# A change to a kernel

A Trainium2 kernel in raw Bass for eight cores. Each change is traced through the code before it is run; then its result is given, and at the end why.

## The inputs

From the reference program:

~~~python
D_MODEL = 1024
BATCH = 4
SEQ = 4096
DEPTH = 1
D_MIX = 2 * D_MODEL
D_POOL = D_MIX // 2
D_MLSTM = D_MIX - D_POOL
POOL_WINDOWS = (2, 4, 8, 16)
N_POOL_GROUPS = len(POOL_WINDOWS)
POOL_GROUP_DIM = D_POOL // N_POOL_GROUPS
N_HEADS = 4
HEAD_DIM = D_MLSTM // N_HEADS
QKV_BLOCK = 4
N_QKV_BLOCKS = D_MLSTM // QKV_BLOCK
CONV_WIDTH = 5
CHUNK = 128
N_DIRS = 2
EPS = 1e-6
NEG_INF = -1e30
def setup_inputs(seed: int = 0) -> dict:
    key = jax.random.key(seed)
    ks = jax.random.split(key, 20)
    nrm = jax.random.normal
    f32 = jnp.float32
    x = nrm(ks[0], (BATCH, SEQ, D_MODEL), f32)
    norm_in_g = 1.0 + 0.1 * nrm(ks[1], (DEPTH, D_MODEL), f32)
    w_in = nrm(ks[2], (DEPTH, D_MODEL, 2 * D_MIX), f32) * D_MODEL ** -0.5
    pool_w = nrm(ks[3], (DEPTH, N_POOL_GROUPS, POOL_GROUP_DIM, POOL_GROUP_DIM), f32) * POOL_GROUP_DIM ** -0.5
    pool_scale = 1.0 + 0.1 * nrm(ks[4], (DEPTH, D_POOL), f32)
    conv_w = nrm(ks[5], (DEPTH, CONV_WIDTH, D_MLSTM), f32) * CONV_WIDTH ** -0.5
    conv_b = 0.01 * nrm(ks[6], (DEPTH, D_MLSTM), f32)
    w_q = nrm(ks[7], (DEPTH, N_QKV_BLOCKS, QKV_BLOCK, QKV_BLOCK), f32) * QKV_BLOCK ** -0.5
    w_k = nrm(ks[8], (DEPTH, N_QKV_BLOCKS, QKV_BLOCK, QKV_BLOCK), f32) * QKV_BLOCK ** -0.5
    w_v = nrm(ks[9], (DEPTH, N_QKV_BLOCKS, QKV_BLOCK, QKV_BLOCK), f32) * QKV_BLOCK ** -0.5
    w_gates = nrm(ks[10], (DEPTH, N_DIRS, 3 * D_MLSTM, 2 * N_HEADS), f32) * (3 * D_MLSTM) ** -0.5
    b_i = 0.1 * nrm(ks[11], (DEPTH, N_DIRS, N_HEADS), f32)
    b_f = jnp.linspace(3.0, 6.0, N_HEADS, dtype=f32) + 0.1 * nrm(ks[12], (DEPTH, N_DIRS, N_HEADS), f32)
    b_gates = jnp.concatenate([b_i, b_f], axis=-1)
    mh_norm_w = 1.0 + 0.1 * nrm(ks[13], (DEPTH, D_MLSTM), f32)
    skip_w = 1.0 + 0.1 * nrm(ks[14], (DEPTH, D_MLSTM), f32)
    w_out = nrm(ks[15], (DEPTH, D_MIX, D_MODEL), f32) * D_MIX ** -0.5
    norm_out_g = 1.0 + 0.1 * nrm(ks[16], (D_MODEL,), f32)
    return {"x": x, "norm_in_g": norm_in_g, "w_in": w_in, "pool_w": pool_w, "pool_scale": pool_scale,
            "conv_w": conv_w, "conv_b": conv_b, "w_q": w_q, "w_k": w_k, "w_v": w_v,
            "w_gates": w_gates, "b_gates": b_gates, "mh_norm_w": mh_norm_w, "skip_w": skip_w,
            "w_out": w_out, "norm_out_g": norm_out_g}
~~~

## The kernel

This version passes the check below. Parts that the changes do not touch are left out, as marked.

~~~python
import numpy as np
import concourse.bass as bass
import concourse.mybir as mybir
from concourse.bass_utils import run_bass_kernel_spmd
F32 = mybir.dt.float32
BF16 = mybir.dt.bfloat16
AF = mybir.ActivationFunctionType
ALU = mybir.AluOpType
D = 1024
SEQ = 4096
NOWN = 2048
EPS = 1e-6
POOL_WINDOWS = (2, 4, 8, 16)
BAND_AT = [0, 130, 262, 398]
BAND_END_AT = [542, 671, 801, 933]
N_BAND = 1072
N_TPE = 9
def merged(*lists):
    placed = []
    for n, elements in enumerate(lists):
        total = sum(w for w, _ in elements) or 1.0
        at = 0.0
        for j, (w, steps) in enumerate(elements):
            placed.append((at / total, n, j, steps))
            at += w
    placed.sort(key=lambda p: p[:3])
    return [s for p in placed for s in p[3]]
def x_list(tiles):
    out = []
    for x in tiles:
        turn = [("xT", x), ("uTd" if x % 2 else "uTa", x)] if x < N_TPE else [("xtr", x)]
        out.append((1.0, ([("xstat", 5)] if x == 5 else []) + [("xn", x)] + ([("xdma", x + 3)] if 5 <= x + 3 < 32 else [])))
        ahead = [("xstat", x + 1)] if x + 1 < 32 and x != 4 else []
        out.append((1.0, turn + ahead + ([("utst", x // 4)] if x % 4 == 3 and x >= 15 else [])))
    return out
def pace(name, i):
    if name == "px":
        return ("mx", 1 + i // 4, 1 + 2 * (i % 4))
    if name == "pz":
        return ("mx", 3 + i // 4, 1 + 2 * (i % 4))
    if name == "mz":
        return ("conv", 7, i)
    return ("U", 0, 28 + i // 4, i % 4)
WO_ROWS = (12, 13, 14, 15, 9, 10, 11, 0, 1, 2, 3)
def paced(steps, names):
    behind = {}
    for name, n in names:
        for i in range(n):
            behind.setdefault(pace(name, i), []).append(("wld", name, i))
    return [s for st in steps for s in [st] + behind.get(st, [])]
def a_list(b):
    out = [(0.0, [("edge", 0)] if b == 0 else [("halo", b)] + ([("edge", 7)] if b == 7 else []))]
    if b == 0:
        for cc in range(8):
            out.append((2.0, [("mx", 0, cc), ("mxh", cc)]))
            if cc >= 1:
                out.append((1.1, [("conv", 0, cc - 1)]))
        out.append((1.1, [("conv", 0, 7)]))
        return out
    for cc in range(8):
        out.append((1.7, [("mx", b, cc)]))
    for cc in range(8):
        out.append((1.1, [("conv", b, cc)]))
    if b >= 4:
        out.append((0.0, [("cst", b)]))
        for cc in range(8):
            out.append((0.25, [("q", b, cc)]))
        out.append((0.0, [("qst", b)]))
    return out
def kv_list(T):
    return [(0.5, ([("ct", T)] if T < 16 else []) + [("vt", T, 0)]), (0.5, [("vt", T, 1), ("va1", T)] + ([("vrst", T)] if T >= 16 else []))]
def scan_list(d, T, kv=()):
    upd = T != (31 if d == 0 else 16)
    out = [(0.6, [("S", 0, T), ("srst", T), ("ctst", T)])] + list(kv) if d == 0 else []
    def u(h):
        return [("U", d, T, h), ("X", d, T, h)] if upd else []
    def cb(h):
        return [("cb", d, T, h)] if upd else []
    def ev(h):
        return [("hf", T, h)] if d == 0 else [("ho", T, h)]
    out.append((0.8, [("B", d, T, 0)]))
    out.append((1.4, [("dn", d, T, 0)] + u(0)))
    out.append((1.4, ev(0) + ev(1) + cb(0) + u(1)))
    out.append((0.8, cb(1) + [("B", d, T, 1)]))
    out.append((1.4, [("dn", d, T, 1)] + u(2)))
    out.append((1.4, ev(2) + ev(3) + cb(2) + u(3)))
    out.append((0.1, cb(3) + ([("hfst", T)] if d == 0 and T < 30 else [])))
    return out
def b_list(b):
    out = [(2.0, ([("ct", T) for T in range(4 * b, 4 * b + 4)] if b >= 4 else []) + [("gate", b), ("gb1", b)]), (3.5, [("gexp", b), ("gln", b)])]
    if b < 4:
        out += [(2.0, [("suf", b)]), (0.8, [("gc", b), ("gz", b)]), (1.0, [("gx", b)])]
        for T in range(4 * b, 4 * b + 4):
            out += kv_list(T)
        out.append((0.8, []))
        for h in range(4):
            out.append((1.0, [("UU", b, h), ("X1", b, h)] + ([("cb", 0, 15, h)] if b == 3 else [])))
        return out
    out += [(0.8, [("gc", b), ("gz", b)]), (1.0, [("gx", b)])]
    out += kv_list(4 * b)
    for T in range(4 * b, 4 * b + 4):
        out += scan_list(0, T, kv_list(T + 1) if T % 4 != 3 else ())
    return out
def px_elements(T):
    return [(1.75, [("px", T, 0)]), (1.75, [("px", T, 1)])]
def bulk_list(p):
    first, second = px_elements(2 * p + 1), px_elements(2 * p) if p >= 8 else []
    if p == 15:
        return first + second + [(1.75, [("mz", p, j)] + ([("wld", "wo2")] if j == 3 else [])) for j in range(4)]
    out = first + [(1.75, [("pz", p + 1, 0)]), (1.75, [("pz", p + 1, 1)])]
    out += [(0.35, [("band", p + 1, 0)]), (1.75, [("pz", p + 1, 2)]), (0.35, [("band", p + 1, 1)]), (1.75, [("pz", p + 1, 3)])]
    if p == 7:
        return out + [(0.35, [("band", 8, 2)]), (0.35, [("band", 8, 3)])]
    out += [(0.0, [("ldu", p - 1)]), (0.35, [("band", p + 1, 2)]), second[0], (0.35, [("band", p + 1, 3)]), second[1]]
    return out + [(1.75, [("mz", p, j)]) for j in range(4)]
LENGTH = {"mx": 1.73, "conv": 1.08, "q": 0.25, "gate": 1.6, "gc": 0.7, "vt": 0.22, "S": 0.45, "B": 0.67, "U": 0.25,
          "px": 1.73, "pz": 1.75, "mz": 1.75, "band": 0.35}
def needs(st):
    if st[0] == "mx":
        b = st[1]
        return [("xtr", min(4 * b + 4, 31))] + ([("vt", 4 * b - 5, 1), ("gate", b - 2)] if b >= 6 else [])
    if st[0] == "conv" and st[1] >= 6:
        return [("S", 0, 4 * st[1] - 5)]
    if st[0] == "q" and st[1] >= 6:
        return [("B", 0, 4 * st[1] - 5, 1)]
    if st[0] == "gate":
        return [("conv", st[1], 7)]
    if st[0] == "ct":
        return [("conv", st[1] // 4, 7)] + ([("U", 0, st[1] - 4, 3)] if st[1] >= 20 else [])
    if st[0] == "S":
        return [("q", st[2] // 4, 7)]
    return []
def scan_blocks(bulk):
    def spread(start, length, elements):
        total, at, out = sum(w for w, _ in elements), 0.0, []
        for w, steps in elements:
            out.append((start + length * at / total, steps))
            at += w
        return out
    scan, gates, fill, tiles = [], [], [], []
    for i in range(4):
        b = 4 + i
        gates += spread(i - 0.25, 0.2, [(1.0, [("ct", 4 * b + n) for n in range(3)] + [("gate", b), ("gb1", b)]), (1.0, [("gexp", b), ("gln", b)]),
                                        (1.0, [("gc", b), ("gz", b)]), (1.0, [("gx", b)])])
        elements = [(0.0, [("ct", 4 * b + 3)])] + kv_list(4 * b)
        for T in range(4 * b, 4 * b + 4):
            elements += scan_list(0, T, kv_list(T + 1) if T % 4 != 3 else ())
        scan += spread(i, 1.0, elements)
        if i < 3:
            fill += spread(i - 0.2, 1.0, a_list(b + 1))
        if i < 2:
            tiles += spread(i - 0.2, 1.0, x_list([x for x in range(4 * b + 9, 4 * b + 13) if x < 32]))
    fill += spread(2.8, 1.2, [(0.0, [("ldu", 14)])] + bulk_list(15)[:4] + bulk[:7])
    del bulk[:7]
    bulk[:0] = bulk_list(15)[4:]
    out, placed, now, pd, bb, state = [], set(("xtr", x) for x in range(25)) | set(("vt", x, 1) for x in range(16)), 0.0, 0.0, 0.0, {}
    placed |= set(("conv", 4, cc) for cc in range(8)) | set(("q", 4, cc) for cc in range(8))
    def ready(st):
        if st[0] == "U":
            return max(pd, state.get(("vt", st[2]), 0.0))
        if st[0] == "B":
            return max(bb, state.get((0, st[2] - 1, 2 * st[3] + 1), 0.0), state.get(("vt", st[2]), 0.0), state.get(("S", st[2]), 0.0))
        if st[0] == "gc":
            return state.get(("gate", st[1]), 0.0)
        if st[0] == "vt":
            return state.get(("gc", st[1] // 4), 0.0)
        return 0.0
    def first(steps):
        return next((st for st in steps if st[0] in LENGTH), None)
    def allowed(steps):
        return all(n in placed for st in steps for n in needs(st))
    while scan or gates or fill or tiles:
        heads = sorted((q[0][0], n) for n, q in enumerate((scan, fill, gates, tiles)) if q and allowed(q[0][1]))
        n = heads[0][1]
        queue = (scan, fill, gates, tiles)[n]
        if n in (0, 2) and first(queue[0][1]) and ready(first(queue[0][1])) > now:
            n = next((m for _, m in heads if m == 1 or m == 0 and n == 2 and not ready(first(scan[0][1]) or ("none",)) > now), n)
        steps = (scan, fill, gates, tiles)[n].pop(0)[1]
        for st in steps:
            if st[0] in LENGTH:
                now = max(now, ready(st)) + LENGTH[st[0]]
            if st[0] == "U":
                pd = now + 1.7
                state[st[1:]] = now + 2.8
            elif st[0] == "B":
                bb = now + 2.4
            elif st[0] == "vt" and st[2] == 1:
                state["vt", st[1]] = now + 2.0
            elif st[0] == "S":
                state["S", st[2]] = now + 1.5
            elif st[0] in ("gate", "gc"):
                state[st] = now + (5.0 if st[0] == "gate" else 2.0)
            placed.add(st)
        out += steps
    return out
def fa_list(T):
    return [(2.5, [("bn", T)]), (2.0, [("rs", T)]), (0.5, [("nm", T)]), (2.5, [("hn", T)]), (0.5, [("sct", T)]),
            (1.5, [("hT", T), ("ymt", T)]), (5.0, [("ym", T)])]
def fb_list(T):
    return [(3.5, [("wo", T, 0), ("oo", T, 0)]), (4.5, [("wo", T, 1), ("oo", T, 1)]), (1.5, [("osq", T)]), (1.0, [("os", T)]),
            (1.0, [("outt", T), ("outst", T)])]
def fold_lists(b):
    if b == 0:
        return [(0.3, [("bdt", i)]) for i in range(32)] + [(0.3, [("fold", cc)]) for cc in range(8)] + [(0.3, [("foldev",)])]
    if b == 1:
        return [(1.5, [("aq", h), ("aqev", h)]) for h in range(2)] + [(0.5, [("ldpw",)])]
    if b == 2:
        return [(1.0, [("pws", g)]) for g in range(4)]
    if b == 3:
        return [(1.0, [("pfold", i)]) for i in range(16)]
    return []
def order():
    steps = [("xdma", x) for x in range(5)] + [("cd", 0), ("xstat", 0), ("cd", 1)]
    for x in range(5):
        steps += [s for _, e in x_list([x]) for s in e] + {0: [("cd", 2)], 1: [("cd", 3)], 2: [("wld", "mx"), ("cd", 4)]}.get(x, [])
    for b in range(5):
        steps += merged(a_list(b), b_list(b - 1) if b > 0 else [], x_list([x for x in range(4 * b + 5, 4 * b + 9) if x < 32]),
                        fold_lists(b))
    bulk = []
    for p in range(14, 6, -1):
        bulk += bulk_list(p)
    steps += scan_blocks(bulk)
    share = sum(w for w, _ in bulk) / 16
    steps = paced(steps, (("px", 8), ("pz", 8), ("mz", 8), ("out", len(WO_ROWS))))
    steps += [("ldx", 30), ("ldx", 29)]
    for T in range(31, 15, -1):
        if T >= 17:
            steps += [("ldc", T - 1), ("ldqv", T - 1)]
        if T == 30:
            steps += [("ldx", 31)]
        if 16 <= T <= 28:
            steps += [("ldx", T)]
        if T == 30:
            steps += [("ldh", 29)]
        if 17 <= T <= 29:
            steps += [("ldh", T - 1)]
        part, w = [], 0.0
        while bulk and (w + bulk[0][0] / 2 <= share * 1.001 or T == 16):
            part.append(bulk.pop(0))
            w += part[-1][0]
        steps += merged(scan_list(1, T) + ([(6.0, [])] if T <= 17 else []), fa_list(T + 1) if T < 31 else [], fb_list(T + 2) if 16 < T < 30 else [], part)
    steps += merged(fa_list(16) + [(3.0, [])], fb_list(18) + fb_list(17)) + [s for _, e in fb_list(16) for s in e]
    return steps
def mm_drain(st):
    kind = st[0]
    return {"xT": ("dve", "uTd") if kind == "xT" and st[1] % 2 else ("act", "uTa"), "mx": ("act", "mx"),
            "conv": ("act", "conv"), "q": ("dve", "q"), "gate": ("dve", "gb1"), "gc": ("act", "gx"), "vt": ("dve", "vt"), "S": ("dve", "SR"), "px": ("act", "px"),
            "pz": ("act", "pz"), "mz": ("act", "mz"), "band": ("dve", "band"), "hT": ("dve", "ymt"), "wo": ("dve", "oo"),
            "aq": ("dve", "aqev"), "pfold": ("act", "pfold")}.get(kind)
class Plan:
    def __init__(self, steps):
        self.steps = steps
        self.nth, self.total = {}, {}
        self.use, self.freed = {}, {"mm": [], "pd": [], "bb": []}
        for st in steps:
            self.total[st[0]] = self.total.get(st[0], 0) + 1
            assert st not in self.nth, st
            self.nth[st] = self.total[st[0]]
            if st[0] == "S":
                self.nth[("SR",) + st[1:]] = self.nth[st]
            kind = st[0]
            if kind == "fold" and st[1] == 0:
                self.take("pd", ("fold",), "dve", ("foldev",))
            elif mm_drain(st):
                engine, drain = mm_drain(st)
                self.take("mm", st, engine, (drain,) + st[1:])
            elif kind == "UU":
                self.take("pd" if st[2] % 2 == 0 else "bb", st, "dve", ("X1",) + st[1:])
            elif kind == "U":
                self.take("pd", st, "dve", ("X",) + st[1:])
            elif kind == "B" and st[1] == 0:
                self.take("bb", st, "act", ("hf", st[2], 2 * st[3] + 1))
            elif kind == "B":
                self.take("bb", st, "dve", ("ho", st[2], 2 * st[3] + 1))
    def take(self, ring, st, engine, drain):
        self.use[st] = len(self.freed[ring])
        self.freed[ring].append((engine, drain))
class Lane:
    def __init__(self, name, eng, sems, plan):
        self.name, self.eng, self.sems, self.plan = name, eng, sems, plan
        self.seen = {}
    def wait_ge(self, sem, n):
        if n > self.seen.get(sem, 0):
            self.eng.wait_ge(self.sems[sem], n)
            self.seen[sem] = n
    def after(self, engine, *step):
        self.wait_ge(engine + "_" + step[0], self.plan.nth[step])
class Sems(dict):
    def __init__(self, nc):
        super().__init__()
        self.nc = nc
    def __missing__(self, name):
        self[name] = self.nc.alloc_semaphore(name="s_" + name)
        return self[name]
class K:
    pass
def bank_free(pe, ring, depth, st):
    u = pe.plan.use[st]
    if u >= depth:
        engine, drain = pe.plan.freed[ring][u - depth]
        pe.after(engine, *drain)
def mm(lane, k, *st):
    return k.MM[lane.plan.use[st] % 4]
def build_program():
    nc = bass.Bass("TRN2", target_bir_lowering=False)
    k = K()
    def din(name, shape, dt=F32):
        return nc.dram_tensor(name, shape, dt, kind="ExternalInput").ap()
    k.xl = din("xl", [SEQ, D])
    k.w_in = din("w_in", [D, 4 * D])
    k.w_pxT = din("w_pxT", [D, D])
    k.w_out = din("w_out", [2 * D, D])
    k.pool_w = din("pool_w", [1024, 256])
    k.w4 = din("w4", [128, 32 * 4])
    k.wg = din("wg", [128, 24 * 16])
    k.small = din("small", [128, 80])
    k.bmask = din("bmask", [128, 128])
    k.bcast = din("bcast", [128, 3 * D])
    k.cst = din("cst", [128, 4 * 128])
    k.ident = din("ident", [128, 128])
    k.bands = din("bands", [128, N_BAND])
    k.out = nc.dram_tensor("out", [NOWN, D], F32, kind="ExternalOutput").ap()
    def dscr(name, shape, dt):
        return nc.dram_tensor(name, shape, dt, kind="Internal").ap()
    k.UT_s = dscr("UT_s", [4, 128, 2, 8, 256], BF16)
    k.UT15_s = dscr("UT15_s", [128, 8, 128], BF16)
    k.C_s = dscr("C_s", [4, 128, 4096], BF16)
    k.Q_s = dscr("Q_s", [4, 128, 4096], BF16)
    k.CT_s = dscr("CT_s", [16, 128, D], BF16)
    k.SR_s = dscr("SR_s", [16, 128, 512], BF16)
    k.VAR_s = dscr("VAR_s", [16, 128, 1028], BF16)
    k.HF_s = dscr("HF_s", [16, 128, D], F32)
    at = [16512]
    def area(size):
        o = at[0]
        at[0] += (size + 31) // 32 * 32
        return o
    def sb(name, shape, dt, offset):
        return nc.alloc_sbuf_tensor_at("sb_" + name, shape, dt, offset=offset)
    def fresh(name, shape, dt):
        n = 1
        for s in shape[1:]:
            n *= s
        return sb(name, shape, dt, area(n * (4 if dt == F32 else 2)))
    o_wmx = area(16384)
    k.WMX = sb("w_mx", [128, 8, D], BF16, o_wmx)
    k.WMZ = sb("w_mz", [128, 8, D], BF16, o_wmx)
    k.WPX = fresh("w_px", [128, 8, D], BF16)
    k.WPZ = fresh("w_pz", [128, 8, D], BF16)
    k.CST = fresh("cst", [128, 3 * 128], F32)
    k.IDB = fresh("idb", [128, 128], BF16)
    k.G_OUT = fresh("g_out", [128, D], F32)
    k.BND = fresh("bnd", [128, N_BAND], BF16)
    k.SM = fresh("sm", [128, 80], F32)
    k.GA = fresh("ga", [128, 16, 8], F32)
    k.GF = fresh("gf", [128, 16, 8], F32)
    k.GD = fresh("gd", [128, 16, 8], F32)
    k.W1 = fresh("w1", [128, 4, 4], F32)
    k.DB = fresh("db", [128, 4], F32)
    k.ZG = fresh("zg", [128, 4, 16], F32)
    k.EX = fresh("ex", [128, 4, 8], F32)
    k.SPL = fresh("spl", [128, 4, 8], F32)
    k.SUF = fresh("suf", [128, 5, 4], F32)
    k.ZW = fresh("zw", [128, 4, 8], F32)
    k.MH = fresh("mh", [128, 4], F32)
    k.SSR = fresh("ssr", [128, 16], F32)
    k.SS = fresh("ss", [128, 8], F32)
    k.DN = fresh("dn", [128, 8], F32)
    k.BS = fresh("bs", [128, 4, 6], F32)
    k.MV = fresh("mv", [128, 4, 2], F32)
    k.RS = fresh("rs", [128, 12], F32)
    k.CS = [fresh(f"cs{h}", [128, 2, 257], F32) for h in range(4)]
    k.ST = [fresh(f"st{i}", [128, 4, 128], BF16) for i in range(2)]
    k.SR = fresh("sr", [128, 4, 128], BF16)
    k.JUNK = fresh("junk", [128, D], BF16)
    o_cb, o_hf = area(4 * 2 * 1056), area(12352)
    k.CB = [[sb(f"cb{i}_{h}", [128, 2, 257], BF16, o_cb + (i * 4 + h) * 1056) for h in range(4)] for i in range(2)]
    k.HF = [sb(f"hf{i}", [128, D], F32, o_hf + i * 4096) for i in range(2)]
    k.VAR = [sb(f"var{i}", [128, 4, 257], BF16, o_hf + 8192 + i * 2080) for i in range(2)]
    k.HF3 = [k.HF[1], k.HF[0], sb("hf3_2", [128, D], F32, o_hf + 8192)]
    k.BDT = sb("bdt", [128, 24, 128], F32, o_cb)
    k.WG = sb("wg", [128, 24, 16], F32, o_cb + 12288)
    k.W4 = sb("w4", [128, 32, 4], F32, o_cb + 13824)
    k.BMASK = sb("bmask", [128, 32, 4], F32, o_cb + 14336)
    k.LS = sb("ls", [128, 128], F32, o_cb + 20288)
    k.PWF = sb("pwf", [128, 8, 256], F32, o_cb)
    k.SCL = sb("scl", [128, D], F32, o_cb + 8192)
    k.PWS = sb("pws", [128, 8, 256], BF16, o_cb + 12288)
    o = area(18944)
    k.G_IN = sb("g_in", [128, D], F32, o)
    k.CD = sb("cd", [128, 40, 128], BF16, o + 4096)
    k.AQ = sb("aq", [128, 8, 128], BF16, o + 14336)
    k.BDV = sb("bdv", [128, 8, 128], BF16, o + 16384)
    k.WF = sb("wf", [128, 16, 16], BF16, o + 18432)
    k.SPZ = [sb(f"spz{i}", [128, 2, 256], BF16, o + i * 1024) for i in range(2)]
    o_gin = o
    k.PX = [sb(f"px{i}", [128, D], BF16, o + 4096 + i * 2048) for i in range(5)]
    k.HN = sb("hn", [128, D], BF16, o + 14336)
    k.CT3 = [sb("ct3_0", [128, D], BF16, o + 16384)]
    o = area(33280)
    k.UT = [sb(f"ut{i}", [128, 8, 528], BF16, o + i * 8448) for i in range(2)]
    k.XT = [sb(f"xt{i}", [128, D], F32, o + 16896 + i * 4096) for i in range(3)]
    k.XN = [sb(f"xn{i}", [128, D], BF16, o + 29184 + i * 2048) for i in range(2)]
    k.WO = sb("w_out", [128, 16, D], BF16, o)
    o = area(16512)
    k.MXT = [sb(f"mxt{i}", [128, 8, 516], BF16, o + i * 8256) for i in range(2)]
    k.UTP = [sb(f"utp{i}", [128, 8, 256], BF16, o + i * 4096) for i in range(2)]
    o_oo2 = o + 8256
    k.TT = sb("tt", [128, 8, 128], F32, o + 12352)
    o = area(16384)
    k.CTB = [sb(f"ctb{i}", [128, 4, 8, 128], BF16, o + i * 8192) for i in range(2)]
    k.SMZ = [sb(f"smz{i}", [128, 8, 256], BF16, o + i * 4096) for i in range(2)]
    k.CT3.append(sb("ct3_1", [128, D], BF16, o_gin + 2048))
    k.C3 = [sb(f"c3_{i}", [128, 8, 128], BF16, o + 8192 + i * 2048) for i in range(3)]
    o = area(16384)
    k.QTB = [sb(f"qtb{i}", [128, 4, 8, 128], BF16, o + i * 8192) for i in range(2)]
    k.Q3 = [sb(f"q3_{i}", [128, 8, 128], BF16, o + 8192 + i * 2048) for i in range(2)]
    k.YM = [sb(f"ym{i}", [128, 8, 128], BF16, o + 12288 + i * 2048) for i in range(2)]
    k.WPXT = sb("w_pxt", [128, 8, D], BF16, o)
    o_yp = o
    o = area(8192)
    k.XT += [sb(f"xt{i}", [128, D], F32, o + (i - 3) * 4096) for i in (3, 4)]
    k.CT = [sb(f"ct{i}", [128, D], BF16, o + i * 2048) for i in range(4)]
    k.OO = [sb(f"oo{i}", [128, D], F32, o + i * 4096) for i in range(2)] + [sb("oo2", [128, D], F32, o_oo2)]
    o = area(8320)
    k.VAF = [sb(f"vaf{i}", [128, 4, 257], BF16, o + i * 2080) for i in range(4)]
    k.VA3 = [sb(f"va3_{i}", [128, 4, 257], BF16, o + 4096 + i * 2080) for i in range(2)]
    k.YPT = [sb(f"ypt{i}", [128, 8, 256], BF16, o_yp + i * 4096) for i in range(2)] + [sb("ypt2", [128, 8, 256], BF16, o)]
    k.MM = [nc.alloc_psum_tensor(f"ps_mm{i}", [128, 512], F32) for i in range(4)]
    k.BB = nc.alloc_psum_tensor("ps_bb", [128, 2, 512], F32)
    k.PD = nc.alloc_psum_tensor("ps_pd", [128, 2, 512], F32)
    k.LF, k.LR, k.ONES = [k.CST[:, i * 128:(i + 1) * 128] for i in range(3)]
    k.CONVB, k.WN, k.SKIP, k.CW, k.GBIAS = k.SM[:, 0:8], k.SM[:, 8:16], k.SM[:, 16:24], k.SM[:, 24:64], k.SM[:, 64:80]
    sems = Sems(nc)
    plan = Plan(order())
    sp_program(Lane("sp", nc.sync, sems, plan), k)
    pool_program(Lane("pool", nc.gpsimd, sems, plan), k)
    act_program(Lane("act", nc.scalar, sems, plan), k)
# ... lines 439 to 443 left out
def nth_of(T, ring):
    return len([t for t in range(16, T + 1) if t % ring == T % ring])
def sp_program(sp, k):
    s, e = sp.sems, sp.eng
    for kind, *a in sp.plan.steps:
# ... lines 449 to 479 left out
        elif kind == "cst":
            b = a[0]
            sp.after("act", "conv", b, 7)
            e.dma_start(out=k.C_s[b - 4, :, :].rearrange("p (t c q) -> p t c q", c=8, q=128),
                        in_=k.CTB[b % 2][:, :, :, :]).then_inc(s[f"cst{b % 2}"], 16)
# ... lines 485 to 489 left out
        elif kind == "ct":
            T = a[0]
            sp.after("act", "conv", T // 4, 7)
            if T < 4:
                sp.after("dve", "xn", 4)
# ... lines 495 to 498 left out
        elif kind == "ctst":
            T = a[0]
            sp.wait_ge(f"ct{T % 4}", 16 * (T // 4 + 1))
            e.dma_start(out=k.CT_s[T - 16, :, :], in_=k.CT[T % 4][:]).then_inc(s[f"ctst{T % 4}"], 16)
        elif kind == "srst":
            T = a[0]
            sp.after("dve", "SR", 0, T)
            e.dma_start(out=k.SR_s[T - 16, :, :].rearrange("p (h t) -> p h t", t=128), in_=k.SR[:, :, :]).then_inc(s["srst"], 16)
        elif kind == "vrst":
            T = a[0]
# ... lines 509 to 512 left out
        elif kind == "hfst":
            T = a[0]
            sp.after("act", "hf", T, 3)
            e.dma_start(out=k.HF_s[T - 16, :, :], in_=k.HF[T % 2][:]).then_inc(s[f"hfst{T % 2}"], 16)
        elif kind == "ldpw":
# ... lines 518 to 520 left out
            e.dma_start(out=k.G_OUT[:], in_=k.bcast[:, D:2 * D]).then_inc(s["c_gout"], 16)
        elif kind == "ldu":
            p = a[0]
            if p >= 13:
                sp.after("pe", "conv", 6, 7)
                sp.after("pe", "gate", 6)
                sp.after("pe", "vt", 27, 1)
                sp.after("pool", "halo", 7)
            if p <= 12:
                sp.after("pe", "pz", p + 2, 3)
                sp.after("pe", "mz", p + 2, 3)
            if p == 7:
                sp.wait_ge("utst1", 16)
                e.dma_start(out=k.UTP[1][:, :, 128:256], in_=k.UT15_s[:, :, :]).then_inc(s["ldu1"], 16)
            else:
                b = p // 2
                sp.wait_ge(f"utst{b % 2}", {4: 32, 5: 48, 6: 64, 7: 80}[b])
                e.dma_start(out=k.UTP[p % 2][:, :, :], in_=k.UT_s[b - 4, :, p % 2, :, :]).then_inc(s[f"ldu{p % 2}"], 16)
        elif kind == "ldc":
            T = a[0]
# ... lines 541 to 549 left out
        elif kind == "ldqv":
            T = a[0]
# ... lines 552 to 569 left out
        elif kind == "ldh":
            T = a[0]
# ... lines 572 to 581 left out
        elif kind == "ldx":
            T = a[0]
# ... lines 584 to 589 left out
            elif T == 29:
                sp.after("pe", "vt", 31, 1)
                sp.after("pe", "gate", 7)
                sp.after("pe", "conv", 7, 7)
            else:
                sp.wait_ge(f"outst{T % 3}", 16 * ldx_nth(T + 3))
            e.dma_start(out=k.OO[T % 3][:], in_=k.xl[T * 128:(T + 1) * 128, :]).then_inc(s[f"ldx{T % 3}"], 16)
        elif kind == "outst":
            T = a[0]
            sp.after("dve", "outt", T)
            e.dma_start(out=k.out[(T - 16) * 128:(T - 15) * 128, :], in_=k.OO[T % 3][:]).then_inc(s[f"outst{T % 3}"], 16)
def ct_free(lane, T):
    if T < 20:
        lane.after("pe", "UU", T // 4 - 1 if T < 16 else 3, 3)
    else:
        lane.after("pe", "U", 0, T - 4, 3)
        lane.wait_ge(f"ctst{T % 4}", 16 * ((T - 4) // 4 - 3))
def c_of(lane, k, T):
    if T == 31:
        lane.after("act", "conv", 7, 7)
        return k.CTB[1][:, 3, :, :]
    lane.wait_ge(f"ldc{T % 3}", 16 * (ldx_nth(T) - (1 if T % 3 == 1 else 0)))
    return k.C3[T % 3]
def qv_of(lane, k, T):
    if T == 31:
        lane.after("dve", "q", 7, 7)
        lane.after("dve", "vt", 31, 1)
        lane.after("pool", "va1", 31)
        lane.after("dve", "SR", 0, 31)
        lane.wait_ge("ct3", 128)
        return k.QTB[1][:, 3, :, :], k.VAR[1], k.CT[3], k.SR
    lane.wait_ge(f"ldqv{T % 2}", 64 * ((31 - T) // 2 + (1 - T % 2)))
    return k.Q3[T % 2], k.VA3[T % 2], k.CT3[T % 2], k.ST[T % 2]
def ldx_nth(T):
    return len([t for t in range(T, 32) if t % 3 == T % 3])
def xt_of(x):
    return x if x in (3, 4) else x % 3
def xt_nth(x):
    return len([t for t in range(x + 1) if xt_of(t) == xt_of(x)])
def wait_turned(lane, x):
    if x < N_TPE:
        lane.after(*(("dve", "uTd", x) if x % 2 else ("act", "uTa", x)))
    else:
        lane.wait_ge(f"tr{x % 2}", 16 * sum(2 if t % 4 == 0 else 1 for t in range(N_TPE + (x - N_TPE) % 2, x + 1, 2)))
def wait_u(lane, x):
    wait_turned(lane, x)
    if x >= 1:
        wait_turned(lane, x - 1)
def pool_program(pool, k):
# ... lines 639 to 646 left out
    for kind, *a in pool.plan.steps:
# ... lines 648 to 663 left out
        elif kind == "edge":
            if a[0] == 0:
                e.memset(k.MXT[0][:, :, 0:2], 0.0).then_inc(s["pool_edge"], 1)
            else:
                pool.after("pe", "conv", 5, 7)
                pool.after("pe", "gate", 5)
                pool.after("pe", "vt", 23, 1)
                e.memset(k.MXT[1][:, :, 514:516], 0.0).then_inc(s["pool_edge"], 1)
        elif kind == "halo":
            b = a[0]
            pool.after("act", "mx", b - 1, 7)
            if b >= 2:
                pool.after("pe", "conv", b - 2, 7)
                pool.after("pe", "gate", b - 2)
                pool.after("pe", "vt", 4 * (b - 2) + 3, 1)
# ... lines 679 to 690 left out
        elif kind == "va1":
            T = a[0]
# ... lines 693 to 704 left out
        elif kind == "wld":
# ... lines 706 to 711 left out
            elif a[0] == "wo2":
                pool.wait_ge("utst1", 80)
                pool.after("pe", "pz", 15, 3)
                pool.after("pe", "mz", 15, 3)
                e.dma_start(out=k.WO[:, 4:9, :], in_=w_out_v[:, 4:9, :], max_dma_last_dim=4096).then_inc(s["c_wo"], 16)
            else:
                name, i = a
                pool.after("pe", *pace(name, i))
                if name == "px":
                    e.dma_start(out=k.WPXT[:, i, :], in_=k.w_pxT[i * 128:(i + 1) * 128, :], max_dma_last_dim=4096).then_inc(s["c_wpxt"], 16)
                elif name == "pz":
                    if i == 0:
                        e.dma_start(out=k.BND[:], in_=k.bands[:, :], max_dma_last_dim=4096).then_inc(s["c_bnd"], 16)
                    e.dma_start(out=k.WPZ[:, i, :], in_=w_in_v[:, i, D:2 * D], max_dma_last_dim=4096).then_inc(s["c_wpz"], 16)
                elif name == "mz":
                    pool.after("pe", "mx", 7, 7)
                    e.dma_start(out=k.WMZ[:, i, :], in_=w_in_v[:, i, 3 * D:4 * D], max_dma_last_dim=4096).then_inc(s["c_wmz"], 16)
# ... lines 729 to 735 left out
        elif kind == "rs":
            T = a[0]
# ... lines 738 to 744 left out
        elif kind == "sct":
            T = a[0]
# ... lines 747 to 751 left out
        elif kind == "ym":
            T = a[0]
# ... lines 754 to 757 left out
            pool.wait_ge("pool_tadd", 32 - T)
            pool.after("act", "mz", p, 3)
            if T <= 29:
                pool.after("pe", "wo", T + 2, 1)
# ... lines 762 to 765 left out
        elif kind == "os":
            T = a[0]
# ... lines 768 to 775 left out
def load_w_mx(pool, k, w_in_v, j):
    pool.eng.dma_start(out=k.WMX[:, :, j * 256:(j + 1) * 256], in_=w_in_v[:, :, 2 * D + j * 256:2 * D + (j + 1) * 256],
                       max_dma_last_dim=4096).then_inc(pool.sems[f"c_wmx{j}"], 16)
def vaf_free(lane, T):
    if 4 <= T < 20:
        lane.after("pe", "UU", T // 4 - 1 if T < 16 else 3, 3)
    elif T >= 20:
        lane.after("pe", "B", 0, T - 4, 1)
        lane.after("pe", "U", 0, T - 4, 3)
def var_free(lane, T):
    if T >= 18:
        lane.wait_ge(f"vrst{T % 2}", 16 * nth_of(T - 2, 2))
    else:
        lane.after("pe", "gc", 3)
        lane.after("pe", "pfold", 15)
def act_program(act, k):
    s, e = act.sems, act.eng
    for kind, *a in act.plan.steps:
# ... lines 794 to 802 left out
        elif kind == "uTa":
# ... lines 804 to 808 left out
            op = e.activation(out=k.UT[b % 2][:, :, i * 128:(i + 1) * 128], in_=src, func=AF.Copy)
            if x >= 4 and i == 0:
                op = e.activation(out=k.UT[(b - 1) % 2][:, :, 512:514], in_=src[:, :, 0:2], func=AF.Copy)
            op.then_inc(s["act_uTa"], 1)
# ... lines 813 to 816 left out
        elif kind == "mx":
            b, cc = a
            act.after("pe", "mx", b, cc)
            if b >= 2:
                act.after("pe", "conv", b - 2, 7)
                act.after("pe", "gate", b - 2)
                act.after("pe", "vt", 4 * (b - 2) + 3, 1)
                act.after("pool", "halo", b - 1)
            n = 510 if b == 7 else 512
            e.activation(out=k.MXT[b % 2][:, cc, 4:4 + n], in_=mm(act, k, kind, *a)[:, 0:n], func=AF.Copy).then_inc(s["act_mx"], 1)
        elif kind == "conv":
            b, cc = a
            act.after("pe", "conv", b, cc)
            act.wait_ge("c_sm", 16)
            if b >= 2:
# ... lines 832 to 846 left out
        elif kind == "gx":
            b = a[0]
            GP = mm(act, k, "gc", b)
# ... lines 850 to 864 left out
        elif kind == "cb":
# ... lines 866 to 871 left out
            act.after("dve", "X", d, T, h)
            if d == 0 and T >= 17:
                act.after("pe", "B", 0, T - 1, h // 2)
            elif d == 0:
# ... lines 876 to 882 left out
        elif kind == "hf":
# ... lines 884 to 889 left out
            e.activation(out=k.HF[T % 2][:, h * 256:(h + 1) * 256], in_=k.BB[:, h % 2, 0:256], func=AF.Copy,
                         scale=k.DN[:, 4 + h:5 + h]).then_inc(s["act_hf"], 1)
        elif kind == "px":
            T, half = a
            act.after("pe", "px", T, half)
            if T >= 27:
                act.after("pe", "conv", 7, 7)
            else:
                act.after("pe", "band", (T + 4) // 2, 3)
            e.activation(out=k.PX[T % 5][:, half * 512:(half + 1) * 512], in_=mm(act, k, kind, *a)[:], func=AF.Copy).then_inc(s["act_px"], 1)
        elif kind == "pz":
            p, j = a
            act.after("pe", "pz", p, j)
            if j >= 2:
                act.after("dve", "band", p, j - 2)
            elif p < 15:
                act.after("dve", "band", p + 1, j + 2)
            e.activation(out=k.SPZ[j % 2][:, :, :], in_=mm(act, k, kind, *a)[:].rearrange("p (c t) -> p c t", t=256),
                         func=AF.Silu).then_inc(s["act_pz"], 1)
        elif kind == "mz":
            p, j = a
            act.after("pe", "mz", p, j)
            if p >= 14:
                act.after("pe", "S", 0, 27)
# ... lines 914 to 924 left out
        elif kind == "hn":
            T = a[0]
# ... lines 927 to 935 left out
        elif kind == "osq":
            T = a[0]
# ... lines 938 to 942 left out
def wait_ut_free(lane, x):
    b = x // 4
    if b == 2:
        lane.after("pe", "mxh", 7)
    elif b > 2:
        lane.after("pe", "mx", b - 2, 7)
    if b >= 5:
        lane.wait_ge(f"utst{b % 2}", {5: 16, 6: 32, 7: 48}[b])
def dve_program(dve, k):
    s, e = dve.sems, dve.eng
    for kind, *a in dve.plan.steps:
# ... lines 954 to 1009 left out
        elif kind == "gz":
            b = a[0]
            GP = mm(dve, k, "gc", b)
# ... lines 1013 to 1050 left out
        elif kind == "S":
            d, T = a
            dve.after("pe", "S", d, T)
            dve.wait_ge("c_cst", 32)
            if d == 0 and T >= 18:
                dve.after("pe", "B", 0, T - 2, 1)
            scores = mm(dve, k, "S", d, T)[:].rearrange("p (h t) -> p h t", t=128)
# ... lines 1058 to 1074 left out
        elif kind == "X":
            d, T, h = a
            dve.after("pe", "U", d, T, h)
            if d == 1 and T == 31:
                dve.after("act", "cb", 0, 30, h)
                op = e.tensor_copy(out=k.CS[h][:, :, :], in_=k.PD[:, :, 0:257])
            else:
                before = T - 1 if d == 0 else T + 1
                dve.after("act", "cb", d, before, h)
                if d == 0 and T == 16:
                    dve.after("dve", "X1", 3, h)
                    scale = 1.0
# ... lines 1087 to 1092 left out
        elif kind == "ho":
            T, h = a
            HF = k.HF3[(31 - T) % 3]
# ... lines 1096 to 1102 left out
        elif kind == "bn":
            T = a[0]
            HF = k.HF3[(31 - T) % 3]
# ... lines 1106 to 1115 left out
        elif kind == "nm":
            T = a[0]
# ... lines 1118 to 1120 left out
        elif kind == "ymt":
            T = a[0]
# ... lines 1123 to 1125 left out
            else:
                dve.after("pe", "vt", 31, 1)
                dve.after("pe", "gate", 7)
                dve.after("pe", "conv", 7, 7)
            e.tensor_tensor(out=k.TT[:, :, :], in0=mm(dve, k, "hT", T).bitcast(BF16).rearrange("p (c q) -> p c q", q=128),
                            in1=k.WN.unsqueeze(2).broadcast_to([128, 8, 128]), op=ALU.mult).then_inc(s["dve_ymt"], 1)
        elif kind == "band":
            p, j = a
            dve.after("pe", "band", p, j)
            dve.after("act", "pz", p, j)
            if p >= 14:
# ... lines 1137 to 1150 left out
        elif kind == "outt":
            T = a[0]
# ... lines 1153 to 1158 left out
def ypt_of(p):
    return (15 - p) % 3
def u_of(lane, k, p):
    if p == 15:
        wait_u(lane, 31)
        return k.UT[1][:, :, 256:512]
    lane.wait_ge(f"ldu{p % 2}", 16 * ((15 - p) // 2 + (1 if p % 2 == 0 else 0)))
    return k.UTP[p % 2]
def pe_program(pe, k):
    s, e = pe.sems, pe.eng
    for st in pe.plan.steps:
        kind, a = st[0], st[1:]
        if st in pe.plan.use and kind not in ("UU", "U", "B"):
            bank_free(pe, "mm", 4, st)
        if kind == "xT":
# ... lines 1174 to 1189 left out
        elif kind == "mx":
# ... lines 1191 to 1198 left out
            op.then_inc(s["pe_mx"], 1)
        elif kind == "conv":
            b, cc = a
            pe.after("act", "mx", b, cc)
# ... lines 1203 to 1214 left out
        elif kind == "q":
            b, cc = a
            pe.after("act", "conv", b, cc)
            pe.after("dve", "aqev", 1)
            e.matmul(mm(pe, k, *st)[:].rearrange("p (t q) -> p t q", q=128), lhsT=k.AQ[:, cc, :], rhs=k.CTB[b % 2][:, :, cc, :],
                     start=True, stop=True).then_inc(s["pe_q"], 1)
        elif kind == "gate":
            b = a[0]
            pe.after("act", "conv", b, 7)
            pe.after("dve", "foldev")
            ps = mm(pe, k, *st)
# ... lines 1226 to 1274 left out
        elif kind == "S":
            d, T = a
            b, i = T // 4, T % 4
            pe.after("act", "conv", b, 7)
            pe.after("dve", "q", b, 7)
            c, q = k.CTB[b % 2][:, i, :, :], k.QTB[b % 2][:, i, :, :]
# ... lines 1281 to 1285 left out
        elif kind == "B":
            d, T, j = a
            b, i = T // 4, T % 4
            bank_free(pe, "bb", 1, st)
            inter = not (d == 1 and T == 31)
            before = T - 1 if d == 0 else T + 1
            if inter:
# ... lines 1293 to 1336 left out
        elif kind == "pfold":
# ... lines 1338 to 1346 left out
            op.then_inc(s["pe_pfold"], 1)
        elif kind == "px":
            T, half = a
            u = u_of(pe, k, T // 2)
# ... lines 1351 to 1355 left out
            op.then_inc(s["pe_px"], 1)
        elif kind in ("pz", "mz"):
            p, j = a
            u = u_of(pe, k, p)
# ... lines 1360 to 1367 left out
            op.then_inc(s["pe_" + kind], 1)
        elif kind == "band":
            p, j = a
            pe.wait_ge("c_bnd", 16)
            pe.after("act", "px", 2 * p - 1, 1)
            ps = mm(pe, k, *st)
            hw = POOL_WINDOWS[j] // 2
            at, end = BAND_AT[j], BAND_END_AT[j]
            for c2 in range(2):
                cc = 2 * j + c2
                o = c2 * 256
                def part(t, lo, hi, col):
                    return e.matmul(ps[:, o + lo:o + hi], lhsT=k.PX[t % 5][:, cc * 128:(cc + 1) * 128], rhs=k.BND[:, col:col + hi - lo],
                                    start=(c2 == 0 and t == 2 * p), stop=(c2 == 1 and t == 2 * p - 1), skip_group_check=True)
                part(2 * p, 0, 128 + hw, at + hw)
                if p == 15:
                    part(31, 128 - hw, 256, end)
                else:
                    part(2 * p + 1, 128 - hw, 256, at)
                    part(2 * p + 2, 256 - hw, 256, at)
                op = part(2 * p - 1, 0, hw, at + 128 + hw)
            op.then_inc(s["pe_band"], 1)
        elif kind == "hT":
            T = a[0]
# ... lines 1392 to 1396 left out
        elif kind == "wo":
            T, half = a
            p, t = T // 2, (T % 2) * 128
            pe.wait_ge("c_wo", 16 * (len(WO_ROWS) + 1))
            pe.after("dve", "band", p, 3)
            ps = mm(pe, k, *st)
            for kk in range(16):
# ... lines 1404 to 1427 left out
def _pvec(v):
    return np.ascontiguousarray(np.asarray(v, np.float32).reshape(-1, 128).T)
_CACHE = {}
def _prep_inputs(x, norm_in_g, w_in, pool_w, pool_scale, conv_w, conv_b, w_q, w_k, w_v, w_gates, b_gates,
# ... lines 1432 to 1445 left out
    bcast = np.concatenate([np.tile(v[None, :], (128, 1)) for v in (f(norm_in_g)[0], f(norm_out_g), f(pool_scale)[0])], 1)
    maps = []
    for core in range(8):
# ... lines 1449 to 1457 left out
        small = np.concatenate([_pvec(f(conv_b)[0]), _pvec(f(mh_norm_w)[0]), _pvec(f(skip_w)[0]), _pvec(cw.reshape(-1)),
                                np.tile(bias16[None, :], (128, 1))], 1)
# ... lines 1460 to 1481 left out
~~~

## The check

Each version is built for the chip and then run in the instruction-level simulator with its race detector on. The run must end, and the outputs must be finite and agree with the reference within bounds. A version can fail by a data race, a semaphore race, a deadlock, NaN or inf, wrong values, a read of memory that it has not written, or a refusal by the build. The simulator fills memory that was never written with NaN and refuses most reads of bytes that still belong to an earlier tile.

## Change 1, to the kernel above

~~~diff
--- before.py
+++ after.py
@@ -127,10 +127,16 @@
         return [("conv", st[1], 7)]
     if st[0] == "ct":
         return [("conv", st[1] // 4, 7)] + ([("U", 0, st[1] - 4, 3)] if st[1] >= 20 else [])
+    if st[0] == "px":
+        return [("conv", 7, 7)]
+    if st[0] == "mz":
+        return [("S", 0, 27)]
+    if st[0] == "band":
+        return [("B", 0, 27, 1)]
     if st[0] == "S":
         return [("q", st[2] // 4, 7)]
     return []
-def scan_blocks(bulk):
+def scan_blocks():
     def spread(start, length, elements):
         total, at, out = sum(w for w, _ in elements), 0.0, []
         for w, steps in elements:
@@ -150,9 +156,7 @@
             fill += spread(i - 0.2, 1.0, a_list(b + 1))
         if i < 2:
             tiles += spread(i - 0.2, 1.0, x_list([x for x in range(4 * b + 9, 4 * b + 13) if x < 32]))
-    fill += spread(2.8, 1.2, [(0.0, [("ldu", 14)])] + bulk_list(15)[:4] + bulk[:7])
-    del bulk[:7]
-    bulk[:0] = bulk_list(15)[4:]
+    fill += spread(2.8, 1.2, [(0.0, [("ldu", 14)])] + bulk_list(15)[:4] + bulk_list(14)[:8] + bulk_list(15)[4:])
     out, placed, now, pd, bb, state = [], set(("xtr", x) for x in range(25)) | set(("vt", x, 1) for x in range(16)), 0.0, 0.0, 0.0, {}
     placed |= set(("conv", 4, cc) for cc in range(8)) | set(("q", 4, cc) for cc in range(8))
     def ready(st):
@@ -217,10 +221,10 @@
         steps += merged(a_list(b), b_list(b - 1) if b > 0 else [], x_list([x for x in range(4 * b + 5, 4 * b + 9) if x < 32]),
                         fold_lists(b))
     bulk = []
-    for p in range(14, 6, -1):
+    for p in range(13, 6, -1):
         bulk += bulk_list(p)
-    steps += scan_blocks(bulk)
-    share = sum(w for w, _ in bulk) / 16
+    steps += scan_blocks()
+    share = sum(w for w, _ in bulk) / 14
     steps = paced(steps, (("px", 8), ("pz", 8), ("mz", 8), ("out", len(WO_ROWS))))
     steps += [("ldx", 30), ("ldx", 29)]
     for T in range(31, 15, -1):
@@ -235,7 +239,9 @@
         if 17 <= T <= 29:
             steps += [("ldh", T - 1)]
         part, w = [], 0.0
-        while bulk and (w + bulk[0][0] / 2 <= share * 1.001 or T == 16):
+        if T >= 30:
+            part = bulk_list(14)[8:14] if T == 31 else bulk_list(14)[14:]
+        while T < 30 and bulk and (w + bulk[0][0] / 2 <= share * 1.001 or T == 16):
             part.append(bulk.pop(0))
             w += part[-1][0]
         steps += merged(scan_list(1, T) + ([(6.0, [])] if T <= 17 else []), fa_list(T + 1) if T < 31 else [], fb_list(T + 2) if 16 < T < 30 else [], part)
~~~

### Trace

1. The diff, hunk by hunk.
 - `needs`: `px` waits in the scheduler for `("conv",7,7)`, `mz` for `("S",0,27)`, `band` for `("B",0,27,1)`.
 - `scan_blocks()` loses its argument. Its fill tail becomes `ldu 14`, px 31 and 30, `bulk_list(14)[:8]`, and `bulk_list(15)[4:]` (mz 15 and `("wld","wo2")`). This touches SMZ (over CTB[0]), SPZ, YPT, UT[1] and WO rows 4 to 8.
 - `order`: `bulk` covers p = 13..7, with `share` over 14.
 - T = 31 gets `bulk_list(14)[8:14]`, T = 30 gets `[14:]`, and lower T pop from `bulk`.
 No lane code, semaphore or buffer is altered. Only step order changes.

2. Completeness of the step set. `bulk_list(14)` indexes as 0-1 px 29; 2-3 pz(15,0..1); 4 band(15,0); 5 pz(15,2); 6 band(15,1); 7 pz(15,3); 8 ldu 13; 9 band(15,2); 10 px(28,0); 11 band(15,3); 12 px(28,1); 13-16 mz(14,0..3). The slices `[:8]`, `[8:14]`, `[14:]` cover 0-16 once. `bulk_list(15)[:4]` and `[4:]` cover px 31, px 30 and mz 15 once. `assert st not in self.nth` holds and no step is lost.

3. Can the scheduler run out of allowed heads? conv(7,7) stands earlier in the same fill queue, from `a_list(7)`. S(0,27) and B(0,27,1) are in the scan queue, and what they need (`q` 6, conv 6) lies ahead in fill, before px. `heads` is not empty.

4. Do the reverse parts put a producer behind its consumer? PE `wo` waits `pe.after("dve", "band", p, 3)`, and wo(2p+1,0) is the first element of `fb_list` at step T = 2p-1, sorted before the `part` list. So band(p,3) must be in a part of T ≥ 2p. A full list weighs 22.4: 3.5 + 7 + 1.4 + 3.5 + 7. The last list (p = 7) weighs 11.9. Total 6·22.4 + 11.9 = 146.3, share 10.45, limit 10.4605.
 - T = 29: at w = 9.45 the next 1.75 gives 10.325, accepted, w = 11.2; `ldu` with weight 0 is then refused. Indices 0-7 are taken.
 - T = 28: indices 8-16, again 9.45 + 0.875 = 10.325 accepted, w = 11.2; the next px is refused.
 Each list takes exactly two T: p = 13 at 29, 28; p = 12 at 27, 26; p = 11 at 25, 24; p = 10 at 23, 22; p = 9 at 21, 20; p = 8 at 19, 18; p = 7 at 17, 16.

5. Tightest consumers. band(9,3) is in `bulk_list(8)`, second half, T = 18; wo(19) is at T = 17. band(10,3) is at T = 20; wo(21) at T = 19. band(14,3) is at T = 28; wo(29) at T = 27. band(8,3) is at T = 16; wo(17) comes after the loop. For `ym`, which waits `act mz p 3`: ym(31) at T = 30 has mz 15 in the scan; ym(30) at T = 29 has mz(14,3) at T = 30; ym(27) at T = 26 has mz(13,3) at T = 28; ym(17) at T = 16 has mz(8,3) at T = 18. The margin on band 9 is one part, but the count is exact, so no wait looks forward.

6. `ldu`. ldu(12) is in the T = 28 part and waits pz(14,3) and mz(14,3). pz(14,3) is index 7 of `bulk_list(13)` at T = 29; mz(14,3) is at T = 30. ldu 13 at T = 31 precedes px 27 at T = 29. ldu 14 stands at 2.8 in fill as before.

7. SPZ and PX rings. `act.after("dve", "band", p, j - 2)` for pz(15,2) and pz(15,3) finds band(15,0) and band(15,1) earlier. pz(14,0) waits band(15,2), placed at T = 31. px 31..27 use slots 1, 0, 4, 3, 2; px 26 waits band(15,3). These close.

8. Moved writer: mz 15 now fills SMZ during the forward scan. SMZ[0..1] span 8192 bytes, the whole of CTB[0], which holds block 6. Could a reader be live? PE readers are S(0,24..27), covered by `act.after("pe", "S", 0, 27)`, and q/gate work of block 6, earlier on PE, whose matmuls complete in program order as the Trainium skill's tensor engine page states.
 The `ct` DMAs of block 6 also fill CT from conv output. In fill order band(15,0) precedes mz 15, and it needs B(0,27,1), which follows U(0,27,0) and U(0,27,1). CT's consumer is U, by `lane.after("pe", "U", 0, T - 4, 3)` in `ct_free`. ACT's wait on pe mz 15 therefore inherits PE's wait for CT of T = 27. The store `cst` of block 6 also reads CTB[0]; ACT's further mz waits (lines 914 on) are left out. The former position, too, preceded any printed ACT or PE use of that store's reload, so a wait there does not depend on position.

9. YPT for p = 15 lies on QTB[0]. B(0,27,1) is its last PE reader; the new `needs` puts band after it, so the DVE wait under `if p >= 14` cannot look forward. WMZ replaces WMX after `pool.after("pe", "mx", 7, 7)`, with loads paced at conv(7,i), before mz 15.

10. Moved load: wo2 writes WO rows 4 to 8, bytes 8192 to 18432 of the area. UT[1] is 8448..16896, XT[0] 16896..20992, and the last 256 bytes of UT[0] are 8192..8448. For UT[1]: `pool.wait_ge("utst1", 80)` and pz/mz 15 on PE close it, with px 30/31 earlier on PE. XT[0] last serves x = 30, and UT[1] is turned for x = 31 after that.

11. UT[0]'s tail: row c = 7 starts at 7392, so 8192..8416 are columns 400..511, which the block 6 `utst0` store reads. wo2 prints no wait on utst0. Formerly all eleven `out` loads, rows 0-3 over UT[0] among them, came earlier on the Pool lane. Where does wo2 fall now? Each scan T has about four stalls of 1.7, each taking one fill matmul. With mx 7 starting near T = 22 or 23, px 31 to pz(15,1) are used up by T = 27, bands open at B(0,27,1), and mz(15,3) lands near T = 29, while out load i = 7 (row 0) follows U(0,29,3). So wo2 probably precedes rows 0-3 yet follows i = 0 at U(0,28,0).

12. Is that unordered? A wait for utst0 on every i of the `out` branch would settle it; those lines (729 to 735) are left out. The Trainium skill's DMA page says DMAs on one queue are not ordered in completion. Printed branches of `wld` put waits unconditionally on every i (`mz` waits mx 7,7 each time), which would already cover i = 0. The suspicion stays open.

13. Deadlock from Pool standing at wo2: it waits for steps that are all earlier in the plan, and every lane walks the same order. The PSUM ring waits are rebuilt by `Plan.take`. No cycle.

14. Weighing. Counts, deadlock and ring checks close. The riskiest access is the wo2 write over UT[0]'s last 256 bytes; a data race is the leading way to fail. The SMZ move is closed by `act.after("pe", "S", 0, 27)` and band's new need. The forecast is a pass, with that reservation.

Verdict before the run: it passes the check (chance of passing: 62 in 100).

### Result

The version passed the check.

## Why change 1 passed

A near version deadlocked:

~~~text
DeadlockException: Deadlock detected!
simulate(): machine quiescent with 5 timeline(s) still parked — deadlock:
  Core 0: ACT waits for PL, PL waits for DVE, DVE waits for PE, PE waits for ACT.
  Core 0: ACT is stuck at I-2399 (EventSemaphore, just before kernel.py:923): s_pool_ym (Sem164) is 1 and must be >= 2. PL I-1236 (TensorTensor, kernel.py:769) would add 1, but comes 3 instructions after I-1233, where PL is stuck; 14 more instructions would add to it.
[cut]
~~~

From that version to this one:

~~~diff
--- before.py
+++ after.py
@@ -157,5 +157,5 @@
         if i < 2:
             tiles += spread(i - 0.2, 1.0, x_list([x for x in range(4 * b + 9, 4 * b + 13) if x < 32]))
-    fill += spread(2.8, 1.2, [(0.0, [("ldu", 14)])] + bulk_list(15)[:4] + bulk_list(14)[:7] + bulk_list(15)[4:] + bulk_list(14)[7:])
+    fill += spread(2.8, 1.2, [(0.0, [("ldu", 14)])] + bulk_list(15)[:4] + bulk_list(14)[:8] + bulk_list(15)[4:])
     out, placed, now, pd, bb, state = [], set(("xtr", x) for x in range(25)) | set(("vt", x, 1) for x in range(16)), 0.0, 0.0, 0.0, {}
     placed |= set(("conv", 4, cc) for cc in range(8)) | set(("q", 4, cc) for cc in range(8))
@@ -225,5 +225,5 @@
         bulk += bulk_list(p)
     steps += scan_blocks()
-    share = sum(w for w, _ in bulk) / 16
+    share = sum(w for w, _ in bulk) / 14
     steps = paced(steps, (("px", 8), ("pz", 8), ("mz", 8), ("out", len(WO_ROWS))))
     steps += [("ldx", 30), ("ldx", 29)]
@@ -240,5 +240,7 @@
             steps += [("ldh", T - 1)]
         part, w = [], 0.0
-        while bulk and (w + bulk[0][0] / 2 <= share * 1.001 or T == 16):
+        if T >= 30:
+            part = bulk_list(14)[8:14] if T == 31 else bulk_list(14)[14:]
+        while T < 30 and bulk and (w + bulk[0][0] / 2 <= share * 1.001 or T == 16):
             part.append(bulk.pop(0))
             w += part[-1][0]
~~~

The place that could most easily have broken is the reuse of SMZ. `k.SMZ` has two buffers, so `mz` of p = 13 rewrites the one filled for p = 15, which the `ym` steps of T = 31 and 30 use (likely; the reading lines are left out). The near run shows the wait: ACT needs `s_pool_ym` at 2, the count after `ym` 30. Each lane walks one order, so a wait on a later step whose inputs need work that this lane does behind the wait never ends. That rule comes from the code and the message.

`ym` 30 belongs to `fa_list(30)`, merged at T = 29. In the near version the bulk list began with p = 13 at T = 31, with share 146.3 / 16 = 9.14. T = 31 took elements 0 to 5, and T = 30 took 6 to 14, including `mz` (13, 0) and (13, 1). ACT therefore met `mz` 13 before its own `hn` 30, which `ym` 30 needs.

The guard is `while T < 30`, with list 14's tail given to T = 31 and 30. With share 10.45, `mz` 13 falls at T = 28, after `ym` 30. Later lists keep that distance: `mz` p at T = 2p + 2, `ym` 2p + 4 at T = 2p + 3. The original also had `mz` 13 at T = 28.

The trace in hindsight. The forecast was right. Step 4 decided it: its recount (share 10.45, two T per list) puts `mz` 13 at T = 28, but step 5 tested only `ym` needing `mz`, never `mz` needing `ym`, the wait that deadlocked the near version. Step 13's "No cycle" likewise left that wait untested.

Step 5 is false where it says "ym(30) at T = 29 has mz(14,3) at T = 30": a 256-column SMZ covers two tiles, so T = 30 belongs to p = 15 and needs `mz` (15, 3). The conclusion stands.

Steps 8 and 12 rested on left-out lines, and step 11's timing was a guess. The simulator reported no race over `wo2`; that settles nothing about the chip.

To carry over. When work is moved between the steps of one shared order, check ring reuse both ways: the consumer after its producer, and the producer's next turn of a two-buffer ring after the old consumer.
